# A change to a kernel

A Trainium2 kernel in raw Bass. Each change is traced through the code before it is run; then its result is given, and at the end why.

## The inputs

From the reference program:

~~~python
D_MODEL = 1024
BATCH = 1
SEQ = 256
DEPTH = 2
MEM_LEN = 256
ATTN_HEADS = 8
ATTN_WIDTH = D_MODEL // 2
ATTN_HEAD_DIM = ATTN_WIDTH // ATTN_HEADS
POOL_GROUPS = 4
POOL_WIDTH = D_MODEL // 4
POOL_GROUP_DIM = POOL_WIDTH // POOL_GROUPS
POOL_WINDOWS = (2, 4, 8, 16)
CONV_GROUPS = 4
CONV_WIDTH = D_MODEL // 4
CONV_K = 3
MIX_WIDTH = ATTN_WIDTH + POOL_WIDTH + CONV_WIDTH
IN_SPLIT_WIDTHS = (ATTN_WIDTH, ATTN_WIDTH, ATTN_WIDTH, POOL_WIDTH, CONV_WIDTH, CONV_WIDTH, CONV_WIDTH)
IN_PROJ_WIDTH = sum(IN_SPLIT_WIDTHS)
DILATED_BRANCHES = ((128, 1), (512, 4), (2048, 16))
MAX_WINDOW = 2048
Q_BLOCK = 128
NEG_INF = -1e30
REL_BUCKETS = 32
REL_MAX_DIST = 128
XATTN_HEADS = 4
XATTN_HEAD_DIM = 128
XATTN_WIDTH = XATTN_HEADS * XATTN_HEAD_DIM
D_FF_DENSE = 2816
N_EXPERTS = 8
TOP_K = 2
D_FF_EXPERT = 3584
N_DENSE = (DEPTH + 1) // 2
N_MOE = DEPTH // 2
EPS = 1e-6
kernel_name = "hybrid_dilated_pool_conv_moe_trunk"
_drawn_inputs = setup_inputs
def setup_inputs(seed: int = 0) -> dict:
    key = jax.random.key(seed)
    ks = jax.random.split(key, 24)
    f32 = jnp.float32
    def w(k, shape, fan_in):
        return jax.random.normal(k, shape, f32) * (fan_in ** -0.5)
    def gain(k, shape):
        return 1.0 + 0.02 * jax.random.normal(k, shape, f32)
    return {
        "x": jax.random.normal(ks[0], (BATCH, SEQ, D_MODEL), f32),
        "mem": jax.random.normal(ks[1], (BATCH, MEM_LEN, D_MODEL), f32),
        "rel_bias": 0.5 * jax.random.normal(ks[2], (REL_BUCKETS, ATTN_HEADS), f32),
        "mem_norm_g": gain(ks[3], (D_MODEL,)),
        "mix_norm_g": gain(ks[4], (DEPTH, D_MODEL)),
        "w_in": w(ks[5], (DEPTH, D_MODEL, IN_PROJ_WIDTH), D_MODEL),
        "conv_w": w(ks[6], (DEPTH, CONV_K, CONV_WIDTH), CONV_K),
        "pool_w": w(ks[7], (DEPTH, POOL_GROUPS, POOL_GROUP_DIM, POOL_GROUP_DIM), POOL_GROUP_DIM),
        "pool_scale": gain(ks[8], (DEPTH, POOL_WIDTH)) + 0.1 * jax.random.normal(ks[9], (DEPTH, POOL_WIDTH), f32),
        "w_out": w(ks[10], (DEPTH, MIX_WIDTH, D_MODEL), MIX_WIDTH),
        "xattn_norm_g": gain(ks[11], (DEPTH, D_MODEL)),
        "wq_x": w(ks[12], (DEPTH, D_MODEL, XATTN_WIDTH), D_MODEL),
        "wkv_x": w(ks[13], (DEPTH, D_MODEL, 2 * XATTN_WIDTH), D_MODEL),
        "wo_x": w(ks[14], (DEPTH, XATTN_WIDTH, D_MODEL), XATTN_WIDTH),
        "ffn_norm_g": gain(ks[15], (DEPTH, D_MODEL)),
        "w13_dense": w(ks[16], (N_DENSE, D_MODEL, 2 * D_FF_DENSE), D_MODEL),
        "w2_dense": w(ks[17], (N_DENSE, D_FF_DENSE, D_MODEL), D_FF_DENSE),
        "router_w": w(ks[18], (N_MOE, D_MODEL, N_EXPERTS), D_MODEL),
        "w13_moe": w(ks[19], (N_MOE, N_EXPERTS, D_MODEL, 2 * D_FF_EXPERT), D_MODEL),
        "w2_moe": w(ks[20], (N_MOE, N_EXPERTS, D_FF_EXPERT, D_MODEL), D_FF_EXPERT),
        "final_norm_g": gain(ks[21], (D_MODEL,)),
    }
def setup_inputs(seed=0):
    import zlib
    import numpy as np
    out = dict(_drawn_inputs(seed))
    spreads = {}
    factors = {'mem_norm_g': 4.799, 'xattn_norm_g': 8.0, 'final_norm_g': 7.555, 'ffn_norm_g': 3.043}
    for name, (base, spread) in spreads.items():
        noise = np.random.default_rng([zlib.crc32(name.encode()), seed]).standard_normal(out[name].shape)
        drawn = base * np.exp(spread * noise) if base else spread * noise
        out[name] = __import__('jax').numpy.asarray(drawn.astype(out[name].dtype))
    for name, factor in factors.items():
        out[name] = (out[name] * factor).astype(out[name].dtype)
    return out
~~~

## The kernel

This version passes the check below. Parts that the changes do not touch are left out, as marked.

~~~python
from contextlib import ExitStack
import numpy as np
import concourse.bass as bass
from concourse import mybir
F32, F32R, I32, BF16 = mybir.dt.float32, mybir.dt.float32r, mybir.dt.int32, mybir.dt.bfloat16
ACT = mybir.ActivationFunctionType
ALU = mybir.AluOpType
AX = mybir.AxisListType
P = 128
D = 1024
KD = D // P
T = 256
NT = T // P
DEPTH = 2
EPS = 1e-6
HEADS, DH = 8, 64
PAIRS = HEADS // 2
# ... lines 18 to 21 left out
XSCALE = XDH ** -0.5
IN_W = 2560
FD = 2816
FE = 3584
NE = 8
OVER = 3
ITEMS = NE + OVER
FT = 512
UNIT = 2048
RAW = 6
SPLIT = 3
LAYER_UNITS = 24
DENSE_UNITS = 36
ITEM_UNITS = 6 * (FE // FT)
DENSE_STEPS = FD // FT
# ... lines 37 to 44 stand in the diff
    large = exact + (np.log(d / exact) / np.log(MAX_DIST / exact) * (BUCKETS - exact)).astype(np.int32)
# ... lines 46 to 67 left out
def unit(w, k0, kn, c0, cn):
# ... lines 69 to 76 stand in the diff
    out.append(unit(wkv, 4, 4, 512, 512))
# ... lines 78 to 92 left out
def weight_blocks(given):
# ... lines 94 to 102 left out
    blocks["moe_units"] = np.concatenate([swiglu_units(w13[e], w2[e], FE) for e in range(NE)])
# ... lines 104 to 121 stand in the diff
    def upto(self, u, half=1):
        return self.halves + (2 * u + half + 1)
    def landed(self, u):
        return (self.rounds + (u // RAW + 1)) * 16
# ... lines 126 to 128 left out
def _build(nc, io, ctx):
    def sb(name, shape, dt=F32):
        return ctx.enter_context(nc.sbuf_tensor(name, shape, dt))
    sems = {}
    def sem(name):
        if name not in sems:
            sems[name] = ctx.enter_context(nc.semaphore(name))
        return sems[name]
# ... lines 137 to 140 left out
    xn = sb("xn", [P, NT, D])
    xT_hi = sb("xT_hi", [P, KD, T], F32R)
    xT_lo = sb("xT_lo", [P, KD, T], F32R)
    memT_hi = sb("memT_hi", [P, KD, T], F32R)
    memT_lo = sb("memT_lo", [P, KD, T], F32R)
    yT_hi = sb("yT_hi", [P, KD, T], F32R)
    yT_lo = sb("yT_lo", [P, KD, T], F32R)
    g_row = sb("g_row", [P, D])
    bias = sb("bias", [P, HEADS, T])
    qk = sb("qk", [P, 2, PAIRS, T])
    v = sb("v", [P, NT, 512])
# ... lines 152 to 157 stand in the diff
    mats = sb("mats", [P, 4, P])
    zeros = sb("zeros", [P, 512], BF16)
    conv_w = sb("conv_w", [P, 3, 2])
    pool_w = sb("pool_w", [P, 2, 64])
    pool_s = sb("pool_s", [P, 2])
    rel = sb("rel", [BUCKETS + 1, HEADS])
    eps_col = sb("eps_col", [P, 1])
    ss = sb("ss", [P, NT])
# ... lines 166 to 168 left out
    rstd = sb("rstd", [P, NT])
# ... lines 170 to 185 left out
    first = sb("first", [P, OVER + 1])
    base = sb("base", [P, NE])
    row = sb("row", [P, 2, NT])
    row_i = sb("row_i", [P, 2, NT], I32)
    info = sb("info", [1, OVER + 1], I32)
# ... lines 191 to 197 stand in the diff
    before = mats[:, 1, :]
    ones = mats[:, 2, :]
# ... lines 200 to 210 stand in the diff
    y_sb = qk_flat[:, 1024:2048]
    xgT_hi = yT_hi[:, 4:8, :].rearrange("p k t -> p (k t)").rearrange("p (k r) -> p k r", k=KD)
# ... lines 213 to 216 left out
    def banks4(b):
        return bank[b][:, :].rearrange("p (k t) -> p k t", t=P)
    block = ctx.enter_context(nc.Block())
    def used(eng, st, u):
        eng.wait_ge(sem("unit_used"), st.upto(u) + 2 * SPLIT)
    def hold(eng, name, count):
        eng.wait_ge(sem(name), count)
        eng.sem_inc(sem("held"), 1)
    @block.sync
    def _(sp):
        def load(st, u, src, width=UNIT):
            hold(sp, "raw_free", st.upto(u))
            sp.dma_start(raw[:, u % RAW, 0:width], src).then_inc(sem(f"raw{u % RAW}"), 16)
        sp.dma_start(x[:, :, :], io["x"][0].rearrange("(t p) d -> p t d", p=P)).then_inc(sem("x_in"), 16)
# ... lines 231 to 257 stand in the diff
            for m in range(RAW):
                load(sg, m, moe[g * RAW + m])
        sp.wait_ge(sem("info_ready"), 1)
# ... lines 261 to 274 left out
    def _(pool):
# ... lines 276 to 280 left out
        pool.wait_ge(sem("rel_ones"), 1)
# ... lines 282 to 292 stand in the diff
            pool.dma_start(conv_w[:, :, :], io["conv_w"][l].rearrange("k (b p) -> p k b", p=P), allow_slow_non_contiguous=True)\
                .then_inc(sem("params_in"), 16)
            pool.dma_start(pool_w[:, :, :], io["pool_w"][l].rearrange("(b h) c d -> (h c) b d", h=2))\
                .then_inc(sem("params_in"), 16)
            pool.dma_start(pool_s[:, :], io["pool_scale"][l].rearrange("(b p) -> p b", p=P), allow_slow_non_contiguous=True)\
# ... lines 298 to 306 stand in the diff
            load_gain(l * 3 + 3, io["ffn_norm_g"][l])
# ... lines 308 to 348 left out
        for c in range(2):
            for t in range(NT):
                pool.indirect_dma_start(back_rows[c * NT + t], None, done, place(c, t))\
# ... lines 352 to 366 stand in the diff
            act.activation(lnv[:, :], ss[:, :], ACT.Ln, scale=1.0 / D, bias=eps_col[:, 0:1])\
                .then_inc(sem("ln_act"), 1)
            act.wait_ge(sem("ln_act"), m + 1)
            act.activation(r0[:, :], lnv[:, :], ACT.Exp, scale=-0.5).then_inc(sem("rstd_guess"), 1)
        def turned_hi(m, banks, dst):
            for i in range(4):
                t, half = i // 2, i % 2
                act.wait_ge(sem("xT_mm"), m * 4 + i + 1)
                act.activation(dst[:, 4 * half:4 * half + 4, t * P:(t + 1) * P], banks4(banks[i]), ACT.Copy)\
                    .then_inc(sem("xT_hi"), 1)
# ... lines 377 to 380 left out
        def hidT_hi(width, tiles, g_bank):
            for t in range(tiles):
                n = width // P
                act.activation(yT_hi[:, 0:n, t * P:(t + 1) * P], banks4(g_bank + t)[:, 0:n, :], ACT.Copy)\
                    .then_inc(sem("hidT_hi"), 1)
# ... lines 386 to 410 stand in the diff
            for t in range(NT):
                act.activation(v[:, t, :], bank[t][:, :], ACT.Copy).then_inc(sem("v_sb"), 1)
            for h in range(HEADS):
                act.wait_ge(sem("logits"), l * HEADS + h + 1)
# ... lines 415 to 446 stand in the diff
            used(act, st, 18)
# ... lines 448 to 455 left out
            for h in range(XHEADS):
# ... lines 457 to 459 left out
                for t in range(NT):
                    act.activation(prob[:, h % 2, t * T:(t + 1) * T], bank[2 + h % 2][:, t * T:(t + 1) * T], ACT.Exp,
                                   scale=XSCALE, bias=nmx[:, h % 2, t:t + 1],
                                   accum_out=den[:, t, h:h + 1]).then_inc(sem("xexp"), 1)
            hi(st, 22, 1024)
            for t in range(NT):
                act.wait_ge(sem("xyT_mm"), l * 2 + t + 1)
                act.activation(yT_hi[:, 0:4, t * P:(t + 1) * P], banks4(4 + t), ACT.Copy).then_inc(sem("xyT_hi"), 1)
# ... lines 468 to 483 stand in the diff
                    act.wait_ge(sem("hidT_mm"), j)
# ... lines 485 to 501 left out
                act.wait_ge(sem("hidT_mm"), DENSE_STEPS + 1)
                hidT_hi(FT // 2, NT, 2)
# ... lines 504 to 512 stand in the diff
            hi(Stream(MOE_BASE, MOE_BASE // RAW), u)
# ... lines 514 to 521 left out
            act.wait_ge(sem("unit_used"), i * (2 * ITEM_UNITS) + 2 * (MOE_BASE + SPLIT))
# ... lines 523 to 526 left out
        def item(i, first=False):
# ... lines 528 to 553 left out
        item(0, first=True)
# ... lines 555 to 558 left out
        with act.Fori(NE, ITEMS) as i:
            with act.If(n_items > i):
                item(i)
            act.nop()
# ... lines 563 to 575 stand in the diff
                    .then_inc(sem("raw_free"), 1)
# ... lines 577 to 583 stand in the diff
            dve.tensor_scalar(nw[:, 0, :], ss[:, :], 1.0 / D, EPS, ALU.mult, ALU.add).then_inc(sem("newton"), 1)
            dve.wait_ge(sem("rstd_guess"), m + 1)
            dve.tensor_tensor(nw[:, 1, :], r0[:, :], r0[:, :], ALU.mult).then_inc(sem("newton"), 1)
            dve.wait_ge(sem("newton"), m * 5 + 2)
            dve.tensor_tensor(nw[:, 2, :], nw[:, 0, :], nw[:, 1, :], ALU.mult).then_inc(sem("newton"), 1)
            dve.wait_ge(sem("newton"), m * 5 + 3)
            dve.tensor_scalar(nw[:, 1, :], nw[:, 2, :], -0.5, 1.5, ALU.mult, ALU.add).then_inc(sem("newton"), 1)
            dve.wait_ge(sem("newton"), m * 5 + 4)
            dve.tensor_tensor(rstd[:, :], r0[:, :], nw[:, 1, :], ALU.mult).then_inc(sem("newton"), 1)
            dve.wait_ge(sem("newton"), m * 5 + 5)
            if isinstance(m, int) and m == 0:
                dve.wait_ge(sem("first_gain_in"), 16)
# ... lines 596 to 602 stand in the diff
                t, half = i // 2, i % 2
                dve.wait_ge(sem("xT_hi"), m * 4 + i + 1)
                s = (slice(None), slice(4 * half, 4 * half + 4), slice(t * P, (t + 1) * P))
                rest(dst_lo[s], banks4(banks[i]), dst_hi[s]).then_inc(sem("xT_lo"), 1)
        def add_to_x(st, units, banks):
            for col in range(2):
                used(dve, st, units[col])
                for t in range(NT):
                    s = slice(col * 512, (col + 1) * 512)
                    last = dve.tensor_tensor(x[:, t, s], x[:, t, s], bank[banks[2 * col + t]][:, :], ALU.add)
            last.then_inc(sem("x_ready"), 1)
# ... lines 614 to 618 left out
        def hidT_lo(width, tiles, g_bank, his):
            n = width // P
            for t in range(tiles):
                dve.wait_ge(sem("hidT_hi"), his + (t + 1))
                s = (slice(None), slice(0, n), slice(t * P, (t + 1) * P))
                rest(yT_lo[s], banks4(g_bank + t)[:, 0:n, :], yT_hi[s]).then_inc(sem("hidT_lo"), 1)
        dve.sem_inc(sem("raw_free"), 2 * RAW)
# ... lines 626 to 664 stand in the diff
                    hold(dve, "logits_mm", l * HEADS + h + 1)
# ... lines 666 to 673 left out
                        .then_inc(sem("logits"), 1)
                if i >= 1:
                    h = i - 1
                    dve.wait_ge(sem("probT_mm"), l * HEADS + h + 1)
# ... lines 678 to 702 stand in the diff
            for t in range(NT):
                dve.tensor_tensor(y_tok[:, t, :].rearrange("p (h d) -> p h d", h=HEADS),
# ... lines 705 to 726 stand in the diff
                                                    conv_w[:, tap, b:b + 1], conv_y[:, b, :], ALU.mult, ALU.add))
# ... lines 728 to 745 stand in the diff
            lo(st, 21, 1024)
# ... lines 747 to 771 left out
            for t in range(NT):
                dve.wait_ge(sem("xyT_hi"), l * 2 + t + 1)
                s = (slice(None), slice(0, 4), slice(t * P, (t + 1) * P))
                rest(yT_lo[s], banks4(4 + t), yT_hi[s]).then_inc(sem("xyT_lo"), 1)
# ... lines 776 to 789 stand in the diff
# ... lines 790 to 803 left out
                hidT_lo(FT // 2, NT, 2, DENSE_STEPS * NT)
# ... lines 805 to 815 stand in the diff
        for u in range(SPLIT):
# ... lines 817 to 876 left out
        def item(i, first=False):
# ... lines 878 to 893 left out
        item(0, first=True)
# ... lines 895 to 902 left out
        for k, gate in enumerate((top[:, 7, :], top[:, 6, :])):
            for t in range(NT):
                dve.wait_ge(sem(f"back{k * NT + t}"), 16)
                if k:
                    dve.wait_ge(sem("combined"), t + 1)
# ... lines 908 to 914 stand in the diff
# ... lines 915 to 917 left out
        def halves(st, u, which=(0, 1)):
# ... lines 919 to 928 stand in the diff
                        kx = k_x + half * n + k
                        mm = passes(bank[b][:, 0:width], x_hi[:, kx, r], x_lo[:, kx, r], h[:, s], lo_[:, s],
                                    first and half == 0 and k == 0, last and half == 1 and k == n - 1)
                mm.then_inc(sem("unit_used"), 1)
        def features_out(st, u, k0, xs, banks, first, last, which=(0, 1)):
            x_hi, x_lo = xs
            for half, h, lo_ in halves(st, u, which):
                for cb in range(4):
                    out = bank[banks[cb // 2]][:, (cb % 2) * T:(cb % 2) * T + T]
                    for k in range(2):
                        s, kx = slice(k * 512 + cb * P, k * 512 + (cb + 1) * P), k0 + 2 * half + k
                        mm = passes(out, h[:, s], lo_[:, s], x_hi[:, kx, :], x_lo[:, kx, :],
                                    first and half == 0 and k == 0 and cb % 2 == 0, last and half == 1 and k == 1)
                mm.then_inc(sem("unit_used"), 1)
        def norm(m, banks):
            for t in range(NT):
                pe.wait_ge(sem("xn_ready"), m * NT + t + 1)
                for half in range(2):
                    for k in range(4):
                        a = (4 * half + k) * P
                        mm = pe.transpose(bank[banks[2 * t + half]][:, k * P:(k + 1) * P], xn[:, t, a:a + P], ident)
                    mm.then_inc(sem("xT_mm"), 1)
        pe.sem_inc(sem("unit_used"), 2 * SPLIT)
        pe.wait_ge(sem("mats_in"), 16)
        pe.wait_ge(sem("zeros"), 1)
# ... lines 954 to 960 stand in the diff
            pe.wait_ge(sem("xT_lo"), l * 16 + 3)
            features_out(st, 0, 0, xs, (4, 5), True, False)
            pe.wait_ge(sem("xT_lo"), l * 16 + 4)
            features_out(st, 1, 4, xs, (4, 5), False, True)
            pe.wait_ge(sem("skew_rows"), 1)
            features_out(st, 2, 0, xs, (6, 7), True, False)
            features_out(st, 3, 4, xs, (6, 7), False, True)
# ... lines 968 to 974 stand in the diff
            for i in range(HEADS + 2):
# ... lines 976 to 978 left out
                        pe.wait_ge(sem("logits"), l * HEADS + h - 1)
# ... lines 980 to 994 left out
                if i >= 2:
                    h = i - 2
                    pe.wait_ge(sem("probT_sb"), l * HEADS + h + 1)
                    d = slice(h * DH, (h + 1) * DH)
                    pe.matmul(bank[4][:, d], probT[:, h % 2, 0:P], v[:, 0, d], start=True, stop=True)
# ... lines 1000 to 1033 stand in the diff
            features_out(st, 18, 4, xs, (0, 1), False, True)
# ... lines 1035 to 1076 left out
            pe.wait_ge(sem("xT_lo"), l * 12 + 15)
# ... lines 1078 to 1087 left out
            def down(st, u, tiles, short=False, last=False):
                for m in range(2):
                    for half, h, lo_ in halves(st, u + m):
                        k = m if short else 2 * m + half
                        for t in range(tiles):
                            r = slice(t * P, (t + 1) * P)
                            for col in ((half,) if short else (0, 1)):
                                s = slice(0, 512) if short else slice(col * 512, (col + 1) * 512)
                                b = bank[4 + (2 * col + t if tiles == 2 else col)]
                                mm = passes(b[:, :], yT_hi[:, k, r], yT_lo[:, k, r], h[:, s], lo_[:, s],
                                            False, last and m == 1 and (short or half == 1))
                        mm.then_inc(sem("unit_used"), 1)
# ... lines 1100 to 1111 stand in the diff
                    pe.wait_ge(sem("hidT_lo"), j * NT)
# ... lines 1113 to 1120 left out
                pe.wait_ge(sem("hid_ready"), (DENSE_STEPS + 1) * NT)
                turn(FT // 2, NT)
# ... lines 1123 to 1129 stand in the diff
            for part in (xT_hi, xT_lo):
                mm = pe.matmul(bank[0][0:2 * NE, 0:T], router_parts[:, k, :], part[:, k, :],
# ... lines 1132 to 1196 left out
    arrays, io = {}, {}
# ... lines 1198 to 1204 left out
        io[name] = nc.dram_tensor(f"in_{name}", a.shape, mybir.dt.from_np(a.dtype), kind="ExternalInput").ap()
# ... lines 1206 to 1209 left out
~~~

## The check

Each version is built for the chip and then run in the instruction-level simulator with its race detector on. The run must end, and the outputs must be finite and agree with the reference within bounds. A version can fail by a data race, a semaphore race, a deadlock, NaN or inf, wrong values, a read of memory that it has not written, or a refusal by the build. The simulator fills memory that was never written with NaN and refuses most reads of bytes that still belong to an earlier tile.

## Change 1, to the kernel above

~~~diff
--- before.py
+++ after.py
@@ -37,8 +37,7 @@
 DENSE_TURNS = DENSE_STEPS + 1
 ITEM_STEPS = FE // FT
 MOE_BASE = DEPTH * LAYER_UNITS + DENSE_UNITS
-DVE_LAYER = 37
-SKEW_W = 384
+SKEW_W, SKEW_P = 384, 32
 def _bucket(dist):
     exact = BUCKETS // 2
     d = np.maximum(dist, 1).astype(np.float32)
@@ -69,8 +68,11 @@
     rows = w[k0 * P:(k0 + kn) * P, c0:c0 + cn]
     return rows.reshape(kn, P, cn).transpose(1, 0, 2).reshape(P, kn * cn)
 def layer_units(w_in, w_out, wkv, wq):
+    cols = list(range(3 * 512))
+    u, b, c, h = (list(range(1536 + 256 * i, 1792 + 256 * i)) for i in range(4))
+    w_in = w_in[:, cols + u + c + h + b]
     out = [unit(w_in, 4 * m, 4, c * 512, 512) for c in range(IN_W // 512) for m in range(2)]
-    out += [unit(w_out, k, 4, c * 512, 512) for c, k in ((0, 0), (1, 0), (0, 4), (1, 4))]
+    out += [unit(w_out, k, 4, c * 512, 512) for c, k in ((0, 4), (1, 4), (0, 0), (1, 0))]
     out += [unit(wkv, 4 * m, 4, 0, 512) for m in range(2)]
     out.append(unit(wkv, 0, 4, 512, 512))
     out += [unit(wq, 4 * m, 4, 0, 512) for m in range(2)]
@@ -104,18 +106,16 @@
     return blocks
 class Chain:
     def __init__(self, eng, sem):
-        self.eng, self.sem, self.base, self.n = eng, sem, 0, 0
+        self.eng, self.sem, self.n = eng, sem, 0
     def step(self, ins):
         ins.then_inc(self.sem, 1)
         self.n += 1
         return ins
     def wait(self):
-        self.eng.wait_ge(self.sem, self.base + self.n)
+        self.eng.wait_ge(self.sem, self.n)
     def link(self, ins):
         self.step(ins)
         self.wait()
-    def restart(self, base):
-        self.base, self.n = base, 0
 class Stream:
     def __init__(self, first, rounds):
         self.halves, self.rounds = first * 2, rounds
@@ -152,6 +152,7 @@
     prob = sb("prob", [P, 2, 512])
     probT = sb("probT", [P, 2, 512])
     conv_u = sb("conv_u", [P, 2, T + 2])
+    pool_u = sb("pool_u", [P, 2, T + 2])
     pool_a = sb("pool_a", [P, 2, T + 16])
     pool_b = sb("pool_b", [P, 2, T + 16])
     pool_inv = sb("pool_inv", [P, 2, T])
@@ -191,7 +192,7 @@
     parts_sb = probT[0:2 * NE, 1, 0:T]
     S = prob[:, 0, 0:NT * P].rearrange("p (t r) -> p t r", t=NT)
     bank = [ctx.enter_context(nc.psum_tensor(f"bank{i}", [P, 512], F32)) for i in range(8)]
-    skew = nc.dram_tensor("skew", [HEADS, P, SKEW_W], F32, kind="Internal")
+    skew = nc.dram_tensor("skew", [HEADS, SKEW_P, SKEW_W], F32, kind="Internal")
     sent = nc.dram_tensor("sent", [(ITEMS + 1) * P, D], F32, kind="Internal").ap()
     done = nc.dram_tensor("done", [(ITEMS + 1) * P, D], F32, kind="Internal").ap()
     ident = mats[:, 0, :]
@@ -200,11 +201,12 @@
     iota = mats[:, 3, :]
     xn_flat = xn[:, :, :].rearrange("p t d -> p (t d)")
     qk_flat = qk[:, :, :, :].rearrange("p a b t -> p (a b t)")
-    mem_sb = bias[:, :, :].rearrange("p h c -> p (h c)").rearrange("p (t d) -> p t d", t=NT)
+    x_tiles = [x[:, t, :] for t in range(NT)]
+    mem_tiles = [v[:, :, :].rearrange("p t c -> p (t c)"), prob[:, :, :].rearrange("p t c -> p (t c)")]
     table = probT[0:BUCKETS + 1, 0, 0:SKEW_W]
-    skew_rows = prob[0:HEADS, 0, 0:SKEW_W]
-    conv_c = xn_flat[:, 0:512].rearrange("p (b t) -> p b t", b=2)
-    conv_y = xn_flat[:, 512:1024].rearrange("p (b t) -> p b t", b=2)
+    skew_rows = probT[0:HEADS, 1, 0:SKEW_W]
+    conv_c = xn_flat[:, 1536:2048].rearrange("p (b t) -> p b t", b=2)
+    conv_y = pool_a[:, :, 16:]
     pooled = xn_flat[:, 1024:1536].rearrange("p (b t) -> p b t", b=2)
     y_tok = xn_flat[:, 0:1024].rearrange("p (t f) -> p t f", t=NT)
     hid = qk_flat[:, 0:1024].rearrange("p (t f) -> p t f", t=NT)
@@ -231,27 +233,32 @@
         sp.dma_start(g_row[:, :], io["mix_norm_g"][0].rearrange("(o d) -> o d", o=1).broadcast_to([P, D]))\
             .then_inc(sem("first_gain_in"), 16)
         sp.dma_start(mats[:, :, :], io["mats"]).then_inc(sem("mats_in"), 16)
-        with sp.Fori(0, DEPTH) as l:
+        for l in range(DEPTH):
             st = Stream(l * (LAYER_UNITS + DENSE_UNITS), l * ((LAYER_UNITS + DENSE_UNITS) // RAW))
             for u in range(20):
                 load(st, u, io["layer_units"][l, u])
+                if l == 0 and u == RAW - 1:
+                    sp.wait_ge(sem("skew_rows"), 1)
+                    sp.dma_start(skew.ap(), skew_rows.unsqueeze(1).broadcast_to([HEADS, SKEW_P, SKEW_W]))\
+                        .then_inc(sem("skew_out"), 16)
+                    sp.wait_ge(sem("skew_out"), 16)
+                    for a in range(0, P, SKEW_P):
+                        sp.dma_start(bias[a:a + SKEW_P, :, :],
+                                     bass.AP(skew, P - 1 - a, [[SKEW_W - 1, SKEW_P], [SKEW_P * SKEW_W, HEADS], [1, T]]))\
+                            .then_inc(sem("bias_in"), 16)
             for i in range(4):
                 load(st, 20 + i, io["wo_units"][l, i], 1024)
-            with sp.If(l < 1):
-                full, halves = io["dense_units"], io["dense_halves"]
-                with sp.Fori(0, 4) as g:
-                    sg = Stream(LAYER_UNITS + g * RAW, LAYER_UNITS // RAW + g)
-                    for m in range(RAW):
-                        load(sg, m, full[g * RAW + m])
+            if l < 1:
+                full, part = io["dense_units"], io["dense_halves"]
                 st = Stream(LAYER_UNITS, LAYER_UNITS // RAW)
-                for u in range(24, 28):
+                for u in range(28):
                     load(st, u, full[u])
                 for m in range(4):
-                    load(st, 28 + m, halves[m], 1024)
+                    load(st, 28 + m, part[m], 1024)
                 for m in range(2):
                     load(st, 32 + m, full[28 + m])
                 for m in range(2):
-                    load(st, 34 + m, halves[4 + m], 1024)
+                    load(st, 34 + m, part[4 + m], 1024)
         moe = io["moe_units"]
         with sp.Fori(0, NE * ITEM_STEPS) as g:
             sg = Stream(g * RAW + MOE_BASE, g + MOE_BASE // RAW)
@@ -282,11 +289,10 @@
         pool.dma_start(rel[0:BUCKETS, :], io["rel_bias"]).then_inc(sem("table_in"), 16)
         pool.dma_start(table, io["bias_table"]).then_inc(sem("table_in"), 16)
         pool.wait_ge(sem("x_in"), 16)
-        pool.dma_start(mem_sb, io["mem"][0].rearrange("(t p) d -> p t d", p=P)).then_inc(sem("mem_in"), 16)
+        for t in range(NT):
+            pool.dma_start(mem_tiles[t], io["mem"][0, t * P:(t + 1) * P, :]).then_inc(sem("mem_in"), 16)
         load_gain(1, io["mem_norm_g"])
         pool.dma_start(pool_inv[:, :, :], io["pool_inv"]).then_inc(sem("params_in"), 16)
-        pool.wait_ge(sem("skew_rows"), 1)
-        pool.dma_start(skew.ap(), skew_rows.unsqueeze(1).broadcast_to([HEADS, P, SKEW_W])).then_inc(sem("skew_out"), 16)
         for l in range(DEPTH):
             if l:
                 pool.wait_ge(sem("x_ready"), l * 3 + 1)
@@ -298,9 +304,6 @@
                 .then_inc(sem("params_in"), 16)
             load_gain(l * 3 + 2, io["xattn_norm_g"][l])
             if l == 0:
-                pool.wait_ge(sem("skew_out"), 16)
-                pool.dma_start(bias[:, :, :], bass.AP(skew, P - 1, [[SKEW_W - 1, P], [P * SKEW_W, HEADS], [1, T]]))\
-                    .then_inc(sem("bias_in"), 16)
                 pool.dma_start(router[:, :, :], io["router_w"][0].rearrange("(k p) e -> p k e", p=P))\
                     .then_inc(sem("router_in"), 16)
                 pool.dma_start(less8[:, :, :], io["less8"]).then_inc(sem("router_in"), 16)
@@ -352,15 +355,15 @@
                     .then_inc(sem(f"back{c * NT + t}"), 16)
     @block.scalar
     def _(act):
-        def hi(st, u, width=UNIT):
+        def hi(st, u, width=UNIT, free=None):
             act.wait_ge(sem(f"raw{u % RAW}"), st.landed(u))
             n = width // 2
             for half in range(2):
-                act.wait_ge(sem("unit_used"), st.upto(u, half))
+                act.wait_ge(sem("unit_used"), st.upto(free[0], free[1]) + 2 * SPLIT if free else st.upto(u, half))
                 act.activation(w_hi[:, u % SPLIT, half, 0:n], raw[:, u % RAW, half * n:(half + 1) * n], ACT.Copy)\
                     .then_inc(sem("unit_hi"), 1)
         def norm(m, src):
-            act.activation(xn[:, 1, :], src[:, 1, :], ACT.Square, accum_out=ss[:, 1:2])\
+            act.activation(xn[:, 1, :], src[1], ACT.Square, accum_out=ss[:, 1:2])\
                 .then_inc(sem("square_act"), 1)
             act.wait_ge(sem("square_act"), m + 1)
             act.wait_ge(sem("square_dve"), m + 1)
@@ -386,25 +389,26 @@
         act.wait_ge(sem("consts"), 1)
         act.preload_act_table_set("natural_log_exp_and_others")
         act.wait_ge(sem("x_in"), 16)
-        norm(0, x)
+        norm(0, x_tiles)
+        hi(Stream(0, 0), 0)
         turned_hi(0, (0, 1, 2, 3), xT_hi)
-        with act.Fori(0, DEPTH) as l:
+        for l in range(DEPTH):
             l1 = l + 1
             st = Stream(l * (LAYER_UNITS + DENSE_UNITS), l * ((LAYER_UNITS + DENSE_UNITS) // RAW))
-            for u in range(4):
+            for u in range(1 if l == 0 else 0, 4):
                 hi(st, u)
             used(act, st, 1)
             for b in range(2):
                 act.activation(qk[:, 0, 2 * b:2 * b + 2, :], bank[4 + b][:, :].rearrange("p (c t) -> p c t", c=2),
                                ACT.Copy, scale=DH ** -0.5).then_inc(sem("q_sb"), 1)
             hi(st, 4)
-            with act.If(l < 1):
+            if l < 1:
                 act.preload_act_table_set("natural_log_exp_and_others")
-                act.wait_ge(sem("mem_in"), 16)
-                norm(1, mem_sb)
+                act.wait_ge(sem("mem_in"), 16 * NT)
+                norm(1, mem_tiles)
             hi(st, 5)
             hi(st, 6)
-            with act.If(l < 1):
+            if l < 1:
                 turned_hi(1, (4, 5, 6, 7), memT_hi)
             hi(st, 7)
             used(act, st, 5)
@@ -415,32 +419,35 @@
                 for t, (a, b) in enumerate(((0, P), (P, 3 * P))):
                     act.activation(prob[:, h % 2, a:b], prob[:, h % 2, a:b], ACT.Exp, bias=nmx[:, h % 2, t:t + 1],
                                    accum_out=den[:, t, h:h + 1]).then_inc(sem("exp"), 1)
-                if h in (1, 4, 6):
-                    hi(st, {1: 8, 4: 9, 6: 10}[h])
-            hi(st, 11)
-            for t in range(NT):
-                act.wait_ge(sem("yTok_mm"), l * 2 + t + 1)
-                act.activation(yT_hi[:, 0:4, t * P:(t + 1) * P], banks4(4 + t), ACT.Copy).then_inc(sem("yT_hi"), 1)
+                if h == 3:
+                    used(act, st, 7)
+                    act.activation(pool_u[:, :, 2:], bank[2][:, :].rearrange("p (b t) -> p b t", b=2), ACT.Copy)\
+                        .then_inc(sem("u_sb"), 1)
+                    act.activation(conv_c, bank[3][:, :].rearrange("p (b t) -> p b t", b=2), ACT.Copy)\
+                        .then_inc(sem("c_sb"), 1)
+                if h in (0, 2, 5, 6):
+                    hi(st, {0: 8, 2: 9, 5: 10, 6: 11}[h])
             act.wait_ge(sem("pool_mm"), l1)
             act.wait_ge(sem("params_in"), l * 48 + 64)
             for b in range(2):
-                act.activation(yT_hi[:, 4 + b, :], bank[2][:, b * T:(b + 1) * T], ACT.Copy, scale=pool_s[:, b:b + 1])\
-                    .then_inc(sem("yT_hi"), 1)
-            used(act, st, 9)
-            act.activation(conv_c, bank[6][:, :].rearrange("p (b t) -> p b t", b=2), ACT.Copy)\
-                .then_inc(sem("c_sb"), 1)
+                act.activation(yT_hi[:, 4 + b, :], bank[6][:, b * T:(b + 1) * T], ACT.Copy, scale=pool_s[:, b:b + 1])\
+                    .then_inc(sem("pool_hi"), 1)
             hi(st, 12)
             act.wait_ge(sem("conv_y"), l1)
-            act.activation(yT_hi[:, 6:8, :], conv_y, ACT.Copy).then_inc(sem("yT_hi"), 1)
-            for u in range(13, 16):
-                hi(st, u)
+            act.activation(yT_hi[:, 6:8, :], conv_y, ACT.Copy).then_inc(sem("conv_hi"), 1)
+            for t in range(NT):
+                act.wait_ge(sem("yTok_mm"), l * 2 + t + 1)
+                act.activation(yT_hi[:, 0:4, t * P:(t + 1) * P], banks4(4 + t), ACT.Copy).then_inc(sem("attn_hi"), 1)
+            hi(st, 13, free=(11, 0))
+            hi(st, 14, free=(11, 1))
+            hi(st, 15)
             act.wait_ge(sem("x_ready"), l * 3 + 2)
-            norm(l * 3 + 2, x)
+            norm(l * 3 + 2, x_tiles)
             hi(st, 16)
-            turned_hi(l * 3 + 2, (0, 1, 2, 3), xT_hi)
+            turned_hi(l * 3 + 2, (0, 1, 6, 7), xT_hi)
             used(act, st, 15)
             for b in range(2):
-                act.activation(qk[:, 1, 2 * b:2 * b + 2, :], bank[6 + b][:, :].rearrange("p (c t) -> p c t", c=2),
+                act.activation(qk[:, 1, 2 * b:2 * b + 2, :], bank[2 + b][:, :].rearrange("p (c t) -> p c t", c=2),
                                ACT.Copy).then_inc(sem("xk_sb"), 1)
             for u in range(17, 20):
                 hi(st, u)
@@ -468,16 +475,16 @@
             hi(st, 23, 1024)
             act.preload_act_table_set("natural_log_exp_and_others")
             act.wait_ge(sem("x_ready"), l * 3 + 3)
-            norm(l * 3 + 3, x)
+            norm(l * 3 + 3, x_tiles)
             turned_hi(l * 3 + 3, (4, 5, 6, 7), xT_hi)
-            with act.If(l < 1):
+            if l < 1:
                 st = Stream(LAYER_UNITS, LAYER_UNITS // RAW)
                 act.preload_act_table(ACT.Silu)
                 for u in range(4):
                     hi(st, u)
                 used(act, st, 3)
                 silu_tiles(FT, NT, 2)
-                with act.Fori(1, DENSE_STEPS) as j:
+                for j in range(1, DENSE_STEPS):
                     sj = Stream(LAYER_UNITS + (j - 1) * 6, LAYER_UNITS // RAW + (j - 1))
                     hi(sj, 4)
                     hi(sj, 5)
@@ -504,9 +511,8 @@
                 hi(st, e + 7, 1024)
                 act.preload_act_table_set("natural_log_exp_and_others")
                 act.wait_ge(sem("x_ready"), 4)
-                norm(4, x)
+                norm(4, x_tiles)
                 turned_hi(4, (0, 1, 2, 3), xT_hi)
-            act.nop()
         act.wait_ge(sem("router_in"), 32)
         act.activation(router_parts[:, :, 0:NE], router[:, :, :], ACT.Copy).then_inc(sem("router_hi"), 1)
         for u in range(SPLIT):
@@ -563,13 +569,13 @@
         rows_out(n_items)
         act.preload_act_table_set("natural_log_exp_and_others")
         act.wait_ge(sem("combined"), 4)
-        norm(3 * DEPTH + 1, x)
+        norm(3 * DEPTH + 1, x_tiles)
     @block.vector
     def _(dve):
         c = Chain(dve, sem("dve_step"))
-        def lo(st, u, width=UNIT):
+        def lo(st, u, width=UNIT, which=(0, 1)):
             n = width // 2
-            for half in range(2):
+            for half in which:
                 dve.wait_ge(sem("unit_hi"), st.upto(u, half))
                 dve.tensor_tensor(w_lo[:, u % SPLIT, half, 0:n], raw[:, u % RAW, half * n:(half + 1) * n],
                                   w_hi[:, u % SPLIT, half, 0:n].bitcast(F32), ALU.subtract)\
@@ -577,7 +583,7 @@
         def rest(out, src, hi_part):
             return dve.tensor_tensor(out, src, hi_part.bitcast(F32), ALU.subtract)
         def norm(m, src):
-            dve.tensor_tensor_reduce(xn[:, 0, :], src[:, 0, :], src[:, 0, :], 1.0, 0.0, ALU.mult, ALU.add,
+            dve.tensor_tensor_reduce(xn[:, 0, :], src[0], src[0], 1.0, 0.0, ALU.mult, ALU.add,
                                      ss[:, 0:1]).then_inc(sem("square_dve"), 1)
             dve.wait_ge(sem("square_dve"), m + 1)
             dve.wait_ge(sem("square_act"), m + 1)
@@ -596,7 +602,7 @@
             else:
                 dve.wait_ge(sem("gain_in"), m * 16)
             for t in range(NT):
-                dve.scalar_tensor_tensor(xn[:, t, :], src[:, t, :], rstd[:, t:t + 1], g_row[:, :],
+                dve.scalar_tensor_tensor(xn[:, t, :], src[t], rstd[:, t:t + 1], g_row[:, :],
                                          ALU.mult, ALU.mult).then_inc(sem("xn_ready"), 1)
         def turned_lo(m, banks, dst_hi, dst_lo):
             for i in range(4):
@@ -626,39 +632,40 @@
         dve.memset(eps_col[:, :], EPS).then_inc(sem("consts"), 1)
         dve.memset(zeros[:, :], 0.0).then_inc(sem("zeros"), 1)
         c.step(dve.memset(conv_u[:, :, :], 0.0))
+        c.step(dve.memset(pool_u[:, :, :], 0.0))
         c.step(dve.memset(pool_a[:, :, :], 0.0))
         c.step(dve.memset(pool_b[:, :, :], 0.0))
         c.wait()
         dve.wait_ge(sem("x_in"), 16)
-        norm(0, x)
+        norm(0, x_tiles)
+        lo(Stream(0, 0), 0, which=(0,))
         turned_lo(0, (0, 1, 2, 3), xT_hi, xT_lo)
         dve.wait_ge(sem("skew_mm"), 1)
         dve.tensor_copy(skew_rows, bank[7][0:HEADS, 0:SKEW_W]).then_inc(sem("skew_rows"), 1)
         dve.sem_inc(sem("x_ready"), 1)
-        head = c.n
-        with dve.Fori(0, DEPTH) as l:
+        for l in range(DEPTH):
             l1 = l + 1
-            c.restart(l * DVE_LAYER + head)
             st = Stream(l * (LAYER_UNITS + DENSE_UNITS), l * ((LAYER_UNITS + DENSE_UNITS) // RAW))
             for u in range(5):
-                lo(st, u)
+                lo(st, u, which=(1,) if l == u == 0 else (0, 1))
             used(dve, st, 3)
             for b in range(2):
                 dve.tensor_copy(qk[:, 1, 2 * b:2 * b + 2, :], bank[6 + b][:, :].rearrange("p (c t) -> p c t", c=2))\
                     .then_inc(sem("k_sb"), 1)
-            with dve.If(l < 1):
-                dve.wait_ge(sem("mem_in"), 16)
-                norm(1, mem_sb)
+            if l < 1:
+                dve.wait_ge(sem("mem_in"), 16 * NT)
+                norm(1, mem_tiles)
             lo(st, 5)
             lo(st, 6)
-            with dve.If(l < 1):
+            if l < 1:
                 turned_lo(1, (4, 5, 6, 7), memT_hi, memT_lo)
             lo(st, 7)
             A, B = pool_a[:, :, 16:], pool_b[:, :, 16:]
-            u_pool = bank[2][:, :].rearrange("p (b t) -> p b t", b=2)
+            U = pool_u[:, :, 2:]
             def back(buf, k):
                 return buf[:, :, 16 - k:16 - k + T]
-            dve.wait_ge(sem("bias_in"), 16)
+            if l == 0:
+                dve.wait_ge(sem("bias_in"), 16 * (P // SKEW_P))
             for i in range(HEADS + 1):
                 if i < HEADS:
                     h = i
@@ -678,25 +685,38 @@
                     if h >= 2:
                         dve.wait_ge(sem("pv_mm"), l * HEADS + h - 1)
                     dve.tensor_copy(probT[:, h % 2, 0:3 * P], bank[h % 2][:, 0:3 * P]).then_inc(sem("probT_sb"), 1)
-                if i == 2:
+                if i == 1:
                     lo(st, 8)
-                elif i == 5:
+                elif i == 3:
                     lo(st, 9)
-                elif i == 6:
-                    used(dve, st, 7)
-                    c.link(dve.tensor_copy(A, u_pool))
-                    c.link(dve.tensor_tensor(B, A, back(pool_a, 1), ALU.add))
+                elif i == 4:
+                    dve.wait_ge(sem("u_sb"), l1)
+                    c.link(dve.tensor_tensor(B, U, pool_u[:, :, 1:T + 1], ALU.add))
                     c.step(dve.tensor_tensor(A[64:128, 0, :], B[64:128, 0, :], back(pool_b, 2)[64:128, 0, :], ALU.add))
                     c.link(dve.tensor_tensor(A[:, 1, :], B[:, 1, :], back(pool_b, 2)[:, 1, :], ALU.add))
-                elif i == 7:
+                elif i == 5:
                     c.link(dve.tensor_tensor(B[:, 1, :], A[:, 1, :], back(pool_a, 4)[:, 1, :], ALU.add))
                     c.link(dve.tensor_tensor(A[64:128, 1, :], B[64:128, 1, :], back(pool_b, 8)[64:128, 1, :], ALU.add))
+                elif i == 6:
                     dve.wait_ge(sem("params_in"), l * 48 + 64)
                     c.step(dve.tensor_tensor(pooled[0:64], B[0:64], pool_inv[0:64, :, :], ALU.mult))
                     c.link(dve.tensor_tensor(pooled[64:128], A[64:128], pool_inv[64:128, :, :], ALU.mult))
-                    dve.tensor_tensor(pooled, pooled, u_pool, ALU.subtract).then_inc(sem("pooled"), 1)
-                elif i == HEADS:
+                    dve.tensor_tensor(pooled, pooled, U, ALU.subtract).then_inc(sem("pooled"), 1)
                     lo(st, 10)
+                elif i == 7:
+                    lo(st, 11)
+            for b in range(2):
+                dve.wait_ge(sem("pool_hi"), l * 2 + b + 1)
+                dve.scalar_tensor_tensor(yT_lo[:, 4 + b, :], bank[6][:, b * T:(b + 1) * T], pool_s[:, b:b + 1],
+                                         yT_hi[:, 4 + b, :].bitcast(F32), ALU.mult, ALU.subtract)\
+                    .then_inc(sem("pool_lo"), 1)
+            dve.wait_ge(sem("c_sb"), l1)
+            used(dve, st, 9)
+            now_u, h_bank, b_bank = conv_u[:, :, 2:], bank[2], bank[3]
+            c.link(dve.tensor_tensor(now_u, conv_c, h_bank[:, :].rearrange("p (b t) -> p b t", b=2), ALU.mult))
+            for b in range(2):
+                c.step(dve.tensor_scalar(conv_y[:, b, :], now_u[:, b, :], conv_w[:, 0, b:b + 1], None, ALU.mult))
+            c.wait()
             dve.wait_ge(sem("exp"), l1 * (2 * HEADS))
             c.link(dve.reciprocal(rden[:, :, :], den[:, :, :]))
             dve.wait_ge(sem("pv_mm"), l1 * HEADS)
@@ -705,22 +725,6 @@
                                   bank[4 + t][:, :].rearrange("p (h d) -> p h d", h=HEADS),
                                   rden[:, t, :].unsqueeze(2).broadcast_to([P, HEADS, DH]), ALU.mult)\
                     .then_inc(sem("y_tok"), 1)
-            lo(st, 11)
-            for t in range(NT):
-                dve.wait_ge(sem("yT_hi"), l * 5 + 1 + t)
-                s = (slice(None), slice(0, 4), slice(t * P, (t + 1) * P))
-                rest(yT_lo[s], banks4(4 + t), yT_hi[s]).then_inc(sem("yT_lo"), 1)
-            for b in range(2):
-                dve.wait_ge(sem("yT_hi"), l * 5 + 4)
-                dve.scalar_tensor_tensor(yT_lo[:, 4 + b, :], bank[2][:, b * T:(b + 1) * T], pool_s[:, b:b + 1],
-                                         yT_hi[:, 4 + b, :].bitcast(F32), ALU.mult, ALU.subtract)\
-                    .then_inc(sem("yT_lo"), 1)
-            dve.wait_ge(sem("c_sb"), l1)
-            now_u, h_bank, b_bank = conv_u[:, :, 2:], bank[7], bank[3]
-            c.link(dve.tensor_tensor(now_u, conv_c, h_bank[:, :].rearrange("p (b t) -> p b t", b=2), ALU.mult))
-            for b in range(2):
-                c.step(dve.tensor_scalar(conv_y[:, b, :], now_u[:, b, :], conv_w[:, 0, b:b + 1], None, ALU.mult))
-            c.wait()
             for tap in (1, 2):
                 for b in range(2):
                     c.step(dve.scalar_tensor_tensor(conv_y[:, b, :], conv_u[:, b, 2 - tap:2 - tap + T],
@@ -728,18 +732,23 @@
                 c.wait()
             dve.tensor_tensor(conv_y, conv_y, b_bank[:, :].rearrange("p (b t) -> p b t", b=2), ALU.mult)\
                 .then_inc(sem("conv_y"), 1)
-            lo(st, 12)
-            dve.wait_ge(sem("yT_hi"), l * 5 + 5)
+            lo(st, 12, which=(0,))
+            dve.wait_ge(sem("conv_hi"), l1)
             dve.wait_ge(sem("conv_y"), l1)
-            rest(yT_lo[:, 6:8, :], conv_y, yT_hi[:, 6:8, :]).then_inc(sem("yT_lo"), 1)
+            rest(yT_lo[:, 6:8, :], conv_y, yT_hi[:, 6:8, :]).then_inc(sem("conv_lo"), 1)
+            for t in range(NT):
+                dve.wait_ge(sem("attn_hi"), l * NT + t + 1)
+                s = (slice(None), slice(0, 4), slice(t * P, (t + 1) * P))
+                rest(yT_lo[s], banks4(4 + t), yT_hi[s]).then_inc(sem("attn_lo"), 1)
+            lo(st, 12, which=(1,))
             lo(st, 13)
             lo(st, 14)
             lo(st, 15)
-            add_to_x(st, (12, 13), (0, 1, 4, 5))
+            add_to_x(st, (12, 13), (0, 1, 6, 7))
             dve.wait_ge(sem("x_ready"), l * 3 + 2)
-            norm(l * 3 + 2, x)
+            norm(l * 3 + 2, x_tiles)
             lo(st, 16)
-            turned_lo(l * 3 + 2, (0, 1, 2, 3), xT_hi, xT_lo)
+            turned_lo(l * 3 + 2, (0, 1, 6, 7), xT_hi, xT_lo)
             for u in range(17, 20):
                 lo(st, u)
             lo(st, 20, 1024)
@@ -776,14 +785,14 @@
             lo(st, 23, 1024)
             add_to_x(st, (21, 23), (0, 1, 2, 3))
             dve.wait_ge(sem("x_ready"), l * 3 + 3)
-            norm(l * 3 + 3, x)
+            norm(l * 3 + 3, x_tiles)
             turned_lo(l * 3 + 3, (4, 5, 6, 7), xT_hi, xT_lo)
-            with dve.If(l < 1):
+            if l < 1:
                 st = Stream(LAYER_UNITS, LAYER_UNITS // RAW)
                 for u in range(4):
                     lo(st, u)
                 gate_tiles(FT, NT, 0)
-                with dve.Fori(1, DENSE_STEPS) as j:
+                for j in range(1, DENSE_STEPS):
                     sj = Stream(LAYER_UNITS + (j - 1) * 6, LAYER_UNITS // RAW + (j - 1))
                     lo(sj, 4)
                     lo(sj, 5)
@@ -805,11 +814,8 @@
                 lo(st, e + 7, 1024)
                 add_to_x(st, (e + 7, e + 7), (4, 5, 6, 7))
                 dve.wait_ge(sem("x_ready"), 4)
-                norm(4, x)
+                norm(4, x_tiles)
                 turned_lo(4, (0, 1, 2, 3), xT_hi, xT_lo)
-            dve.nop()
-        assert c.n == DVE_LAYER, c.n
-        c.restart(head + DEPTH * DVE_LAYER)
         dve.wait_ge(sem("router_in"), 32)
         dve.wait_ge(sem("router_hi"), 1)
         rest(router_parts[:, :, NE:2 * NE], router[:, :, :], router_parts[:, :, 0:NE]).then_inc(sem("router_lo"), 1)
@@ -908,7 +914,7 @@
                 dve.scalar_tensor_tensor(x[:, t, :], back_rows[k * NT + t], gate[:, t:t + 1], x[:, t, :],
                                          ALU.mult, ALU.add).then_inc(sem("combined"), 1)
         dve.wait_ge(sem("combined"), 4)
-        norm(3 * DEPTH + 1, x)
+        norm(3 * DEPTH + 1, x_tiles)
     @block.tensor
     def _(pe):
         def passes(out, hi_l, lo_l, hi_r, lo_r, start, stop):
@@ -919,10 +925,10 @@
             for half in which:
                 pe.wait_ge(sem("raw_free"), st.upto(u, half) + 2 * RAW)
                 yield half, w_hi[:, u % SPLIT, half, :], w_lo[:, u % SPLIT, half, :]
-        def tokens_out(st, u, kn, width, xs, banks, first, last):
+        def tokens_out(st, u, kn, width, xs, banks, first, last, which=(0, 1)):
             x_hi, x_lo, k_x = xs
             n = kn // 2
-            for half, h, lo_ in halves(st, u):
+            for half, h, lo_ in halves(st, u, which):
                 for t, b in enumerate(banks):
                     for k in range(n):
                         s, r = slice(k * width, (k + 1) * width), slice(t * P, (t + 1) * P)
@@ -954,7 +960,7 @@
         norm(0, (0, 1, 2, 3))
         pe.wait_ge(sem("table_in"), 32)
         pe.matmul(bank[7][0:HEADS, 0:SKEW_W], rel[:, :], table, start=True, stop=True).then_inc(sem("skew_mm"), 1)
-        with pe.Fori(0, DEPTH) as l:
+        for l in range(DEPTH):
             l1 = l + 1
             st = Stream(l * (LAYER_UNITS + DENSE_UNITS), l * ((LAYER_UNITS + DENSE_UNITS) // RAW))
             xs = (xT_hi, xT_lo)
@@ -968,7 +974,7 @@
             tokens_out(st, 4, 4, 512, (xT_hi, xT_lo, 0), (0, 1), True, False)
             pe.wait_ge(sem("q_sb"), l1 * 2)
             pe.wait_ge(sem("k_sb"), l1 * 2)
-            with pe.If(l < 1):
+            if l < 1:
                 norm(1, (4, 5, 6, 7))
             tokens_out(st, 5, 4, 512, (xT_hi, xT_lo, 4), (0, 1), False, True)
             pe.wait_ge(sem("xT_lo"), 8)
@@ -1000,34 +1006,39 @@
                     pe.matmul(bank[5][:, d], probT[:, h % 2, P:2 * P], v[:, 0, d], start=True, stop=False)
                     pe.matmul(bank[5][:, d], probT[:, h % 2, 2 * P:3 * P], v[:, 1, d], start=False, stop=True)\
                         .then_inc(sem("pv_mm"), 1)
-                if i < 4:
-                    features_out(st, 6 + i // 2, 4 * (i // 2), xs, (2, 3), i < 2, i >= 2, which=(i % 2,))
-            pe.wait_ge(sem("logits"), l1 * HEADS)
-            features_out(st, 8, 0, xs, (6, 7), True, False)
+                if i == 4:
+                    pe.wait_ge(sem("u_sb"), l1)
+                    pe.wait_ge(sem("c_sb"), l1)
+                if i < 8:
+                    features_out(st, 6 + i // 2, 4 * (i // 2 % 2), xs, (2, 3), i // 2 in (0, 2), i // 2 in (1, 3),
+                                 which=(i % 2,))
+                if i == 7:
+                    hold(pe, "params_in", l * 48 + 64)
+                    hold(pe, "pooled", l1)
+                    for b in range(2):
+                        for g in range(2):
+                            r = slice(g * 64, g * 64 + 64)
+                            mm = pe.matmul(bank[6][r, b * T:(b + 1) * T], pool_w[r, b, :], pooled[r, b, :],
+                                           start=True, stop=True)
+                    mm.then_inc(sem("pool_mm"), 1)
+            pe.wait_ge(sem("pool_lo"), l1 * 2)
+            tokens_out(st, 10, 4, 512, (yT_hi, yT_lo, 4), (0, 1), True, False, which=(0,))
+            tokens_out(st, 11, 4, 512, (yT_hi, yT_lo, 4), (6, 7), True, False, which=(0,))
             for t in range(NT):
                 pe.wait_ge(sem("y_tok"), l * 2 + t + 1)
                 for k in range(4):
                     mm = pe.transpose(bank[4 + t][:, k * P:(k + 1) * P], y_tok[:, t, k * P:(k + 1) * P], ident)
                 mm.then_inc(sem("yTok_mm"), 1)
-            hold(pe, "params_in", l * 48 + 64)
-            hold(pe, "pooled", l1)
-            for b in range(2):
-                for g in range(2):
-                    r = slice(g * 64, g * 64 + 64)
-                    mm = pe.matmul(bank[2][r, b * T:(b + 1) * T], pool_w[r, b, :], pooled[r, b, :],
-                                   start=True, stop=True)
-            mm.then_inc(sem("pool_mm"), 1)
-            features_out(st, 9, 4, xs, (6, 7), False, True)
-            pe.wait_ge(sem("yT_lo"), l * 5 + 2)
-            tokens_out(st, 10, 4, 512, (yT_hi, yT_lo, 0), (0, 1), True, False)
-            tokens_out(st, 11, 4, 512, (yT_hi, yT_lo, 0), (4, 5), True, False)
-            pe.wait_ge(sem("yT_lo"), l * 5 + 5)
-            tokens_out(st, 12, 4, 512, (yT_hi, yT_lo, 4), (0, 1), False, True)
-            tokens_out(st, 13, 4, 512, (yT_hi, yT_lo, 4), (4, 5), False, True)
+            pe.wait_ge(sem("conv_lo"), l1)
+            tokens_out(st, 10, 4, 512, (yT_hi, yT_lo, 4), (0, 1), False, False, which=(1,))
+            tokens_out(st, 11, 4, 512, (yT_hi, yT_lo, 4), (6, 7), False, False, which=(1,))
+            pe.wait_ge(sem("attn_lo"), l1 * NT)
+            tokens_out(st, 12, 4, 512, (yT_hi, yT_lo, 0), (0, 1), False, True)
+            tokens_out(st, 13, 4, 512, (yT_hi, yT_lo, 0), (6, 7), False, True)
             ms = (memT_hi, memT_lo)
-            features_out(st, 14, 0, ms, (6, 7), True, False)
-            features_out(st, 15, 4, ms, (6, 7), False, True)
-            norm(l * 3 + 2, (0, 1, 2, 3))
+            features_out(st, 14, 0, ms, (2, 3), True, False)
+            features_out(st, 15, 4, ms, (2, 3), False, True)
+            norm(l * 3 + 2, (0, 1, 6, 7))
             tokens_out(st, 16, 4, 512, (memT_hi, memT_lo, 0), (4, 5), True, False)
             pe.wait_ge(sem("xT_lo"), l * 12 + 12)
             features_out(st, 17, 0, xs, (0, 1), True, False)
@@ -1100,12 +1111,12 @@
             def clear(banks):
                 for b in banks:
                     pe.matmul(bank[b][:, :], zeros[:, 0:P], zeros[:, :], start=True, stop=False, skip_group_check=True)
-            with pe.If(l < 1):
+            if l < 1:
                 st = Stream(LAYER_UNITS, LAYER_UNITS // RAW)
                 up(st, 0, lambda: pe.wait_ge(sem("xT_lo"), 16), FT, xs, (0, 1))
                 up(st, 2, None, FT, xs, (2, 3))
                 clear((4, 5, 6, 7))
-                with pe.Fori(1, DENSE_STEPS) as j:
+                for j in range(1, DENSE_STEPS):
                     sj = Stream(LAYER_UNITS + (j - 1) * 6, LAYER_UNITS // RAW + (j - 1))
                     pe.wait_ge(sem("hid_ready"), j * NT)
                     up(sj, 4, lambda: turn(FT, NT), FT, xs, (0, 1))
@@ -1123,7 +1134,6 @@
                 pe.wait_ge(sem("hidT_lo"), (DENSE_STEPS + 1) * NT)
                 down(st, e + 6, NT, short=True, last=True)
                 norm(4, (0, 1, 2, 3))
-            pe.nop()
         pe.wait_ge(sem("xT_lo"), 16 * DEPTH - 4)
         pe.wait_ge(sem("router_lo"), 1)
         for k in range(KD):
~~~

### Trace

1. The diff, in order.
- Constants: `DVE_LAYER` goes and `SKEW_P = 32` arrives.
- `layer_units`: the columns of `w_in` become q,k,v,u,c,h,b, and the `w_out` units go k=4 first.
- `Chain`: loses `base` and `restart`.
- Buffers: new `pool_u`. `skew` shrinks to 32 rows per head. `mem` moves from `bias` to `v` and `prob`, `skew_rows` to `probT[:,1]`, `conv_c` to `xn` 1536:2048, and `conv_y` onto `pool_a`.
- SP: unrolled, and takes over the skew and bias DMAs. Pool: `mem` comes in as two DMAs.
- ACT: `hi` gains `free`. At h=3 banks 2 and 3 are emptied. `yT_hi` splits into `pool_hi`, `conv_hi`, `attn_hi`.
- DVE: the pool chain reads `pool_u`; `lo` gains `which`; the conv work is interleaved.
- PE: units 6–9 inside the head loop on banks 2,3; pool output to bank 6; units 10,11 by halves; bank changes for norm and xk.

2. Weights. Source columns are u=1536, b=1792, c=2048, h=2304. The new order puts u,c in units 6,7 and h,b in 8,9. `features_out` sends two column blocks to each bank, so bank 2=u, 3=c, then 2=h, 3=b. The readers are `bank[2]` to `pool_u`, `bank[3]` to `conv_c`, then `h_bank, b_bank = ... bank[2], bank[3]`. They match. Units 10,11 hold rows 512 onward (pool, conv) and pair with `yT` offset 4. Units 12,13 pair with offset 0. `add_to_x(st, (12, 13), (0, 1, 6, 7))` matches the banks.

3. Skew. Partition i of block a reads offset 127−a+383i, which is row i, column 127−(a+i). That equals the old column for p=a+i. The extremes are column 0 and column 127+255=382, under 384. SP waits `skew_out` 16 between write and read. Four DMAs give 64 on `bias_in`; DVE waits 16·(128/32)=64, the total. The Trainium skill says only the full count shows that data landed, and the total is full for all four.

Could SP wait for ever at u=5? `skew_rows` needs norm 0, the table, and unit 0 half 0, whose load was issued earlier. It cannot.

4. Moved buffers.
- `skew_rows` in `probT[:,1]` is read by SP's DMA. DVE first writes that slot at head 1, after `bias_in` 64, hence after the read. `table` in `probT[:,0]` is read by the matmul that `skew_mm` closes.
- `mem`: ACT waits 32 for two DMAs, and so does DVE. ACT overwrites `v` after `used(act, st, 5)`. PE runs norm(1), which waits on both `xn_ready`, before unit 5, so DVE has finished with `v`. `prob` was read by ACT's Square, which DVE awaits through `square_act`.

5. Split slots (three). The use order of halves is 10h0, 11h0, 10h1, 11h1, giving local counts 21, 22, 23, 24. Unit 13 reuses unit 10's slot and needs 23: `free=(11, 0)` gives 2·11+0+1=23, plus 6 for the initial increment. Unit 14 reuses 11's slot and needs 24: `(11, 1)` gives 24. Unit 12 reuses 9, and 15 reuses 12, both in normal order. DVE still writes halves in order: unit 0 half 0 before the loop and half 1 inside it; 12 half 0 and half 1 around the attention remainder. `raw_free` therefore counts correctly.

6. Head loop.
- PE does unit 6 at i=0,1, 7 at 2,3, 8 at 4,5, 9 at 6,7.
- ACT prepares 8 at h=0 (slot of 5), 9 at h=2 (slot of 6, used by i=1), 10 at h=5 (slot of 7, i=3), 11 at h=6 (slot of 8, i=5). DVE's `lo` follows at i=1, 3, 6, 7.
- ACT h=3 waits unit 7, which PE finishes at i=3. PE i=4 then waits `u_sb` and `c_sb` before overwriting banks 2,3. DVE i=4 waits `u_sb`.

No wait points forward around this ring.

7. Pool arithmetic. B=U+U shifted by 1; A upper row block 0 is sum 4; B block 1 is sum 8; A upper block 1 is sum 16. The unused A lower block 0 is never read. Columns 0–15 of `pool_a` and 0–1 of `pool_u` stay zero from the memsets. `conv_y` overwrites A only after the linked `pooled` operation, and the next layer's A write follows `conv_hi` and DVE's own remainder, so the alias holds. Partition starts at 64 agree among the SBUF inputs.

8. Bank 6 for the pool product. Does head 6's logit still sit there at i=7? The logits lines are left out; the old code waited all logits before using 6,7, so they live there. The matching transposes at i=7 need exp of head 6, and ACT takes `logits` h+1 before that exp. Writing bank 6 is then ordered, as far as the printed waits show.

9. Reads of bank 6. ACT runs two copies, b=0 and b=1, each with `.then_inc(sem("pool_hi"), 1)`. DVE waits `l * 2 + b + 1`, so its b=0 read may begin while ACT's b=1 read of the same bank is running. Before, it waited `l * 5 + 4`, after both. The columns and outputs differ, so no byte is both written and read. Yet the Trainium skill's PSUM page says two engines on one bank and quadrant collide, reads against reads included.

Would they meet? ACT goes straight from `pool_mm` into two 256-column copies. DVE must first get head 7's transposes, which PE issues after `pool_mm`, and copy 384 columns from PSUM. After that copy ACT is probably past b=1, but no semaphore says so. This is a possible conflict on hardware, and a fault here only if read against read is counted.

10. The rest of the banks.
- Unit 11 writes 6,7 after `pool_lo` 2, which implies both ACT and DVE reads. Unit 10 writes 0,1 after `probT_sb` 8.
- y transposes into 4,5 follow `y_tok` for the same t. Unit 14 writes 2,3 after `conv_lo`, which follows `conv_y` and with it the last reads of both.
- norm into 0,1,6,7 follows `xn_ready`, after the additions that read them. xk is read from 2,3. Its later overwrite lies in left-out lines, but using xk needs `xk_sb`.
- Unit 16 writes 4,5 after `attn_lo`.

11. xn regions: `y_tok` 0:1024, `pooled` 1024:1536, `conv_c` 1536:2048 are disjoint. Their readers finish before the next norm through `x_ready`. `conv_c` is written after `used` 7, which follows PE's norm(1) transposes.

12. Late dependency chain. DVE waits `conv_hi`, then `attn_hi`. ACT waits `conv_y` first and `yTok_mm` second. PE's transposes need only `pool_lo`, `y_tok` and 10h0, 11h0. No cycle. Unrolled dense units keep raw slots and rounds: layer 1 begins at round 10 = 60/6. `pool_u` adds about 2 KiB per partition.

13. Weighing. Slots, counters and values agree throughout. The riskiest access is DVE's early read of bank 6. It overlaps ACT in no written byte, and DVE's wait for head 7's probabilities likely keeps it behind. If a bank conflict between reads is reported, the failure is a data race. A pass is somewhat more likely.

Verdict before the run: it passes the check (chance of passing: 62 in 100).

### Result

The version failed with a data race.

~~~text
PsumBankConflict: PSUM bank conflict (core 0): DVE READ(bank6) and the earlier Activation READ(bank6) both use PSUM bank 6, partitions 0-31, and nothing orders them: the earlier instruction is Activation instruction #62 and engine DVE is only synchronized with Activation instructions through #61.
Prior Instruction I-811 : ACT Activation out=[dt.float32r@yT_hi_set+1280:[[2048, 128], [1, 256]]] in=[dt.float32@bank6_set+256:[[512, 128], [1, 256]], 0, dt.float32@pool_s_set+1:[[2, 128], [1, 1]], 0] func=ActivationFunctionType.Copy  update:S[pool_hi]++1
Current Instruction I-2133 : DVE TensorScalarPtr wait:S[pool_hi]>=1 out=[dt.float32r@yT_lo_set+1024:[[2048, 128], [1, 256]]] in=[dt.float32@bank6_set:[[512, 128], [1, 256]], dt.float32@pool_s_set:[[2, 128], [1, 1]], dt.float32@yT_hi_set+1024:[[2048, 128], [1, 256]]] op0=AluOpType.mult reverse0=False op1=AluOpType.subtract reverse1=False apply_transpose=False is_tensor_scalar_addr=False is_scalar_tensor_tensor=True is_tensor_tensor_scan=False negate_second_output=False  update:S[pool_lo]++1
~~~

## Trying a fix

Step 9 found this fault. Activation I-811 is the b=1 copy, reading bank6 from column 256; DVE I-2133 is the b=0 operation, released by pool_hi>=1 and so synchronized only through Activation #61. The repair must supply both pool_hi increments before DVE's first bank 6 read.

~~~diff
--- before.py
+++ after.py
@@ -707,5 +707,5 @@
                     lo(st, 11)
             for b in range(2):
-                dve.wait_ge(sem("pool_hi"), l * 2 + b + 1)
+                dve.wait_ge(sem("pool_hi"), l1 * 2)
                 dve.scalar_tensor_tensor(yT_lo[:, 4 + b, :], bank[6][:, b * T:(b + 1) * T], pool_s[:, b:b + 1],
                                          yT_hi[:, 4 + b, :].bitcast(F32), ALU.mult, ALU.subtract)\
~~~

ACT adds two to `pool_hi` per layer, so `l1 * 2` is reached exactly when both copies out of bank 6 are complete, in either layer. ACT waits only for `pool_mm` and `params_in` there, so no cycle arises. The other printed hi and rest pairs use one bank per increment. A second conflict hidden by this one, likely in left-out head or cross-attention lines whose banks moved, is the main risk; a pass remains more likely. Chance of passing: 80 in 100.

The patched version passed the check.

The run confirms that requiring both `pool_hi` increments removes the conflict; the patched version was not run on a chip. The patch cures the fault. It gives up only the overlap of ACT's b=1 copy with DVE's b=0 read, which was the fault itself. Inside the loop the second wait is already met, so one wait before the loop would do. "The other printed hi and rest pairs use one bank per increment" does not fit `conv_hi`, whose pair reads `conv_y` in SBUF. The risk about left-out lines was a guess.

## Why change 1 failed

The Trainium skill's PSUM page decides the case: two engines on one bank and quadrant collide, reads against reads and disjoint columns included. Before the change, `dve.wait_ge(sem("yT_hi"), l * 5 + 4)` held DVE until both ACT copies were complete.

On a chip the page reports `PSUM_COLLISION` and wrong data for colliding readers if the two overlap in time. DVE must first copy head 7's probabilities, so an actual overlap is not certain; not run.

The trace in hindsight. Step 9 found the pair and the missing order, then went wrong in its last sentences: "a fault here only if read against read is counted", after citing a page that counts it. It also leaned on "ACT is probably past b=1", a timing guess where a race detector asks for a semaphore. Step 13 carried both into the forecast. The step already had the wait on the first of two increments set beside the old wait on both.

Step 4's closing of the `mem` move is thin for `prob`: `square_act` covers ACT's Square on `src[1]`, while DVE's normalising read of `src[1]` is closed by `xn_ready` ahead of PE's norm(1). Step 13's "Slots, counters and values agree throughout" is too broad: the count on `pool_hi` is met after the first copy, while the bank needs both. The same step does name that read as the riskiest access. No second fault was named, and the patched version passed without one showing.

To carry over. When a shared semaphore wait is split per part of one PSUM bank, check that semaphores put each other engine's access to that bank and those 32-partition quadrants wholly before or wholly after each part's access, even for disjoint columns and read against read; a likely delay is no order.
